# A change to a kernel

A Trainium2 kernel in Tile. Each change is traced through the code before it is run; then its result is given, and at the end why.

## The inputs

From the reference program:

~~~python
D_MODEL = 1024
BATCH = 1
SEQ = 512
DEPTH = 1
DEC_BATCH = 8
DEC_SEQ = 4
PAST_LEN = 1024
PAGE_SIZE = 128
A_HEADS = 8
A_HEAD_DIM = 64
A_WIDTH = A_HEADS * A_HEAD_DIM
B_HEADS = 4
B_KEY_DIM = 128
B_VAL_DIM = 128
B_KEY_WIDTH = B_HEADS * B_KEY_DIM
B_WIDTH = B_HEADS * B_VAL_DIM
MIX_WIDTH = A_WIDTH + B_WIDTH
PROJ_SPLITS = (A_WIDTH, A_WIDTH, A_WIDTH, B_KEY_WIDTH, B_KEY_WIDTH, B_WIDTH, B_WIDTH)
IN_WIDTH = 3 * A_WIDTH + 2 * B_KEY_WIDTH + 2 * B_WIDTH
MOBA_BLOCK = 256
MOBA_TOPK = 3
Q_CHUNK = 64
HG_CHUNK = 16
N_BUCKETS = 32
REL_MAX_DIST = 4096
D_FF = 2816
NORM_EPS = 1e-6
NEG_INF = -1e30
kernel_name = 'hymba_moba_hgrn2_macaron_step'
_drawn_inputs = setup_inputs
def setup_inputs(seed: int = 0) -> dict:
    key = jax.random.key(seed)
    ks = jax.random.split(key, 24)
    n_pages = PAST_LEN // PAGE_SIZE
    n_used = DEC_BATCH * n_pages
    n_phys = n_used + n_used // 4
    def nrm(k, shape, scale):
        return scale * jax.random.normal(k, shape, jnp.float32)
    def gain(k, shape):
        return 1.0 + 0.02 * jax.random.normal(k, shape, jnp.float32)
    page_table = jax.random.permutation(ks[5], n_phys)[:n_used].reshape(DEC_BATCH, n_pages).astype(jnp.int32)
    return {
        'x_prompt': nrm(ks[0], (BATCH, SEQ, D_MODEL), 1.0),
        'x_sample': nrm(ks[1], (DEC_BATCH, DEC_SEQ, D_MODEL), 1.0),
        'cache_k': nrm(ks[2], (DEPTH, n_phys, PAGE_SIZE, A_HEADS, A_HEAD_DIM), 1.0),
        'cache_v': nrm(ks[3], (DEPTH, n_phys, PAGE_SIZE, A_HEADS, A_HEAD_DIM), 1.0),
        'state_hgrn': nrm(ks[4], (DEPTH, DEC_BATCH, B_HEADS, B_KEY_DIM, B_VAL_DIM), 0.5),
        'page_table': page_table,
        'rel_bias_table': nrm(ks[6], (N_BUCKETS, A_HEADS), 0.5),
        'lb_logits': nrm(ks[7], (DEPTH + 1, B_KEY_WIDTH), 1.0),
        'ffn1_norm': gain(ks[8], (DEPTH, D_MODEL)),
        'ffn1_gate': nrm(ks[9], (DEPTH, D_MODEL, D_FF), D_MODEL ** -0.5),
        'ffn1_up': nrm(ks[10], (DEPTH, D_MODEL, D_FF), D_MODEL ** -0.5),
        'ffn1_down': nrm(ks[11], (DEPTH, D_FF, D_MODEL), D_FF ** -0.5),
        'mix_norm': gain(ks[12], (DEPTH, D_MODEL)),
        'w_in': nrm(ks[13], (DEPTH, D_MODEL, IN_WIDTH), D_MODEL ** -0.5),
        'q_norm': gain(ks[14], (DEPTH, A_HEAD_DIM)),
        'k_norm': gain(ks[15], (DEPTH, A_HEAD_DIM)),
        'hgrn_out_norm': gain(ks[16], (DEPTH, B_WIDTH)),
        'w_out': nrm(ks[17], (DEPTH, MIX_WIDTH, D_MODEL), MIX_WIDTH ** -0.5),
        'ffn2_norm': gain(ks[18], (DEPTH, D_MODEL)),
        'ffn2_gate': nrm(ks[19], (DEPTH, D_MODEL, D_FF), D_MODEL ** -0.5),
        'ffn2_up': nrm(ks[20], (DEPTH, D_MODEL, D_FF), D_MODEL ** -0.5),
        'ffn2_down': nrm(ks[21], (DEPTH, D_FF, D_MODEL), D_FF ** -0.5),
    }
def setup_inputs(seed=0):
    import zlib
    import numpy as np
    out = dict(_drawn_inputs(seed))
    spreads = {}
    factors = {'ffn1_norm': 6.325,
     'q_norm': 200.0,
     'k_norm': 26.833,
     'hgrn_out_norm': 159.987,
     'ffn2_norm': 26.22,
     'rel_bias_table': 57.36,
     'cache_k': 3.148,
     'cache_v': 3.152}
    for name, (base, spread) in spreads.items():
        noise = np.random.default_rng([zlib.crc32(name.encode()), seed]).standard_normal(out[name].shape)
        drawn = base * np.exp(spread * noise) if base else spread * noise
        out[name] = __import__('jax').numpy.asarray(drawn.astype(out[name].dtype))
    for name, factor in factors.items():
        out[name] = (out[name] * factor).astype(out[name].dtype)
    return out
~~~

## The kernel

This version passes the check below. Parts that the changes do not touch are left out, as marked.

~~~python
from contextlib import ExitStack
import numpy as np
import concourse.bacc as bacc
import concourse.bass as bass
import concourse.tile as tile
from concourse import mybir
from concourse.bass_utils import run_bass_kernel_spmd
F32 = mybir.dt.float32
F32R = mybir.dt.float32r
I32 = mybir.dt.int32
U8 = mybir.dt.uint8
AF = mybir.ActivationFunctionType
ALU = mybir.AluOpType
AX = mybir.AxisListType
PSUM = bass.MemoryType.PSUM
DRAM = bass.MemoryType.DRAM
D = 1024
KD = D // 128
SEQ = 512
DB = 8
DS = 4
NS = DB * DS
T = SEQ + NS
HT = T // 2
FF = 2816
NFF = FF // 128
FGROUPS = ((0, 8), (8, 8), (16, 6))
AW = 512
HEADS = 8
HD = 64
BH = 4
PAST = 1024
PAGE = 128
NPHYS = 80
EPS = 1e-6
NEG = -1e30
SCALE = HD ** -0.5
COLS = {"qa": 0, "ka": 512, "va": 1024, "qb": 1536, "fb": 2048, "ib": 2560, "gb": 3072}
BUCKET_STARTS = (16, 23, 32, 46, 64, 91, 128, 182, 256, 363, 512, 725, 1024)
RLEN = 1155
RTOP = 1027
RWIN = 639
MAGIC = 1597463007.0
NZ = 4
MANUAL = True
IN_ORDER = [(n, int(j)) for n, j in (x.split(":") for x in (
# ... lines 47 to 76 left out
class Engine:
    BASE = {"dve": 0.07, "act": 0.1, "pool": 0.15}
    ELEM = {"dve": 1.04e-3, "act": 0.83e-3, "pool": 2.0e-3}
    def __init__(self, order, part, real):
        self.order, self.part, self.real = order, part, real
    @staticmethod
    def tensors(args, kw):
        for x in list(args) + list(kw.values()):
            t = getattr(x, "tensor", x)
            if hasattr(t, "name") and hasattr(x, "shape"):
                yield t.name
    @staticmethod
    def free(ap):
        n = 1
        for d in ap.shape[1:]:
            n *= d
        return n
    def __getattr__(self, op):
        real = getattr(self.real, op)
        def call(*args, **kw):
            r = real(*args, **kw)
            names = list(self.tensors(args, kw))
            if op == "dma_start":
                self.order.dma(self.part, 4 * args[1].shape[0] * self.free(args[1]), names)
            elif op == "indirect_dma_start":
                self.order.dma(self.part, 4 * args[0].shape[0] * self.free(args[0]),
                               names + [args[3].ap.tensor.name], 1.0)
            else:
                self.order.spend(self.part, self.cost(op, args, kw), names, op)
            return r
# ... lines 107 to 120 left out
class Order:
    def __init__(self):
        self.free = dict.fromkeys(("pe", "dve", "act", "pool", "sp", "dma"), 0.0)
        self.written, self.touched, self.slots = {}, {}, {}
        self.t = 0.0
        self.count = 0
        self.chains = []
    def born(self, pool, tag, bufs, name):
        q = self.slots.setdefault((id(pool), tag), [])
        if len(q) == bufs:
            old = q.pop(0)
            self.written[name] = self.touched[name] = self.touched.get(old, 0.0)
        q.append(name)
    def start(self, part, names):
        s = self.free[part]
        for i, n in enumerate(names):
            t = self.touched.get(n, 0.0) if i == 0 else self.written.get(n, 0.0)
            s = max(s, t + 0.1)
        return s
# ... lines 140 to 157 left out
    def dma(self, part, size, names, cost=0.06):
        s = self.start(part, names)
        self.free[part] = s + cost
        e = max(self.free["dma"], s + cost + 1.5) + size / 330e3
        self.free["dma"] = e
        for n in names:
            self.touched[n] = max(e, self.touched.get(n, 0.0))
        self.written[names[0]] = e + 0.3
    def spawn(self, gen, prio=0):
        self.count += 1
        c = {"gen": gen, "ready": self.t, "prio": prio, "wait": None, "n": self.count}
        self.chains.append(c)
    def step(self, c):
        self.t = c["ready"]
        try:
            c["wait"] = next(c["gen"])
        except StopIteration:
            self.chains.remove(c)
        c["ready"] = self.t
    def run(self, backbone):
        wait, done = None, False
        def able(c):
            return c["wait"] is None or c["wait"]()
        while not done or self.chains:
            now = self.free["pe"]
            ready = [c for c in self.chains if able(c)]
            due = [c for c in ready if c["ready"] <= now]
            if due:
                self.step(min(due, key=lambda c: (c["prio"], c["n"])))
            elif not done and (wait is None or wait()):
                self.t = 0.0
                try:
# ... lines 190 to 192 left out
            else:
                assert ready, "every chain waits for another"
                c = min(ready, key=lambda c: c["ready"])
                self.free["pe"] = max(now, c["ready"])
                self.step(c)
class Core:
    def __init__(self, nc, order):
        self.tensor = Engine(order, "pe", nc.tensor)
        self.vector = Engine(order, "dve", nc.vector)
        self.scalar = Engine(order, "act", nc.scalar)
        self.gpsimd = Engine(order, "pool", nc.gpsimd)
        self.sync = Engine(order, "sp", nc.sync)
        self.allow_non_contiguous_dma = nc.allow_non_contiguous_dma
class Build:
    def __init__(self, tc, a, o, ctx):
        self.tc, self.a, self.o, self.ctx = tc, a, o, ctx
        self.order = Order()
        self.nc = Core(tc.nc, self.order)
        self.n = 0
    def tl(self, pool, shape, tag, dt=F32, bufs=1):
        self.n += 1
        t = pool.tile(list(shape), dt, name=f"{tag}_{self.n}", tag=tag, bufs=bufs)
        self.order.born(pool, tag, bufs, t.name)
        return t
    def mm2(self):
        return self.tl(self.ps, [128, 2, 512], "mm", bufs=2)
    def sm(self):
        return self.tl(self.ps, [128, 512], "sm", bufs=4)
    @staticmethod
    def halves(x):
        return x.rearrange("p (h t) -> p h t", h=2)
    @staticmethod
    def tiles(x):
        return x.rearrange("p (i c) -> p i c", i=4)
    def weight_blocks(self):
        a, out = self.a, []
        def block(m, r0, nk, c0):
            out.append((m[r0:r0 + 128 * nk, c0:c0 + 128], nk))
        def ffn(p):
            for g0, ng in FGROUPS:
                for f in range(g0, g0 + ng):
                    block(a[p + "_gate"][0], 0, KD, 128 * f)
                    block(a[p + "_up"][0], 0, KD, 128 * f)
                for m in range(KD):
                    block(a[p + "_down"][0], 128 * g0, ng, 128 * m)
        ffn("ffn1")
        for n, j in IN_ORDER:
            block(a["w_in"][0], 0, KD, COLS[n] + 128 * j)
        for m in range(KD):
            block(a["w_out"][0], 0, KD, 128 * m)
        ffn("ffn2")
        return out
    def w_dma(self):
        if self.w_loaded < len(self.blocks):
            src, nk = self.blocks[self.w_loaded]
            raw = self.tl(self.wp, [128, 8, 128], "raw", bufs=2)
            self.nc.sync.dma_start(raw[:, :nk], src.rearrange("(k p) m -> p k m", p=128))
            self.w_raw.append((raw, nk))
            self.w_loaded += 1
    def w_split(self):
        if self.w_raw:
            nc = self.nc
            raw, nk = self.w_raw.pop(0)
            hi = self.tl(self.wp, [128, 8, 128], "whi", F32R, bufs=2)
            lo = self.tl(self.wp, [128, 8, 128], "wlo", F32R, bufs=2)
            nc.scalar.copy(hi[:, :nk], raw[:, :nk])
            nc.vector.tensor_tensor(lo[:, :nk], raw[:, :nk], hi[:, :nk].bitcast(F32), op=ALU.subtract)
            self.w_ready.append((hi, lo))
    def weights_start(self):
        self.blocks = self.weight_blocks()
        self.w_loaded, self.w_raw, self.w_ready = 0, [], []
        self.w_dma()
        self.w_dma()
    def next_w(self):
        if not self.w_ready:
            self.w_split()
            self.w_dma()
        w = self.w_ready.pop(0)
        self.w_split()
        self.w_dma()
        return w
    def gemm(self, ps, x, nk):
        nc = self.nc
        hi, lo = self.next_w()
        for k in range(nk):
            xh, xl = x[k]
            for i, (ww, xx) in enumerate(((hi, xh), (hi, xl), (lo, xh))):
                for h in range(2):
                    nc.tensor.matmul(ps[:, h, :HT], ww[:, k], xx[:, h * HT:(h + 1) * HT],
                                     start=k == 0 and i == 0, stop=k == nk - 1 and i == 2)
            yield
    def split_x(self, src, k, scale):
        nc = self.nc
        hi = self.tl(self.xp, [128, T], f"xh{k}", F32R)
        lo = self.tl(self.xp, [128, T], f"xl{k}", F32R)
        if scale is None:
            nc.scalar.copy(hi, src)
            nc.vector.tensor_tensor(lo, src, hi.bitcast(F32), op=ALU.subtract)
        else:
            nc.scalar.activation(hi, src, AF.Identity, scale=scale)
            nc.vector.scalar_tensor_tensor(lo, src, scale, hi.bitcast(F32), op0=ALU.mult, op1=ALU.subtract)
        return hi, lo
    def rsqrt(self, src, scale, n, tag):
        nc = self.nc
        v = self.tl(self.sp, [128, n], "v_" + tag)
        nc.vector.tensor_scalar(v, src, scale, EPS, op0=ALU.mult, op1=ALU.add)
        yi = self.tl(self.sp, [128, n], "y_" + tag, I32, bufs=2)
        t = self.tl(self.sp, [128, n], "t_" + tag)
        nc.vector.tensor_scalar(yi, v.bitcast(I32), 1, None, op0=ALU.logical_shift_right)
        nc.vector.tensor_scalar(yi, yi, -1.0, MAGIC, op0=ALU.mult, op1=ALU.add)
        y = yi.bitcast(F32)
        for _ in range(3):
            nc.vector.tensor_tensor(t, y, y, op=ALU.mult)
            nc.vector.scalar_tensor_tensor(t, t, -0.5, v, op0=ALU.mult, op1=ALU.mult)
            nc.vector.scalar_tensor_tensor(y, t, 1.5, y, op0=ALU.add, op1=ALU.mult)
        return y
    TOK0 = (0, 128, 256, 384, T - 128)
    def norm_add(self, m, x):
        nc = self.nc
        if m == 0:
            self.sq = self.tl(self.sp, [128, T], "sqsum")
            nc.scalar.activation(self.sq, x, AF.Square)
        else:
            s = self.tl(self.sp, [128, T], "sq1", bufs=2)
            nc.scalar.activation(s, x, AF.Square)
            nc.gpsimd.tensor_tensor(self.sq, self.sq, s, op=ALU.add)
    def norm(self):
        nc = self.nc
        self.R = None
        yield
        pa, pb = self.sm(), self.sm()
        for i, t0 in enumerate(self.TOK0):
            p = pa[:, 128 * i:128 * i + 128] if i < 4 else pb[:, :128]
            nc.tensor.matmul(p, self.sq[:, t0:t0 + 128], self.ones, start=True, stop=True)
        v = self.tl(self.sp, [128, 5], "nv")
        nc.vector.tensor_copy(v[:, :4], self.tiles(pa)[:, :, 0])
        nc.vector.tensor_copy(v[:, 4:], pb[:, :1])
        r = self.rsqrt(v, 1.0 / D, 5, "n")
        yield
        pa, pb = self.sm(), self.sm()
        for i in range(5):
            p = pa[:, 128 * i:128 * i + 128] if i < 4 else pb[:, :128]
            nc.tensor.matmul(p, r[:, i:i + 1].to_broadcast([128, 128]), self.ident, start=True, stop=True)
        R = self.tl(self.sp, [128, T], "R")
        nc.vector.tensor_copy(R[:, :SEQ], pa)
        nc.scalar.copy(R[:, SEQ:], pb[:, 96:128])
        self.R = R
    def have_R(self):
        return self.R is not None
    def ffn(self, pool, x, xg, done, aside=None):
        nc = self.nc
        for g0, ng in FGROUPS:
            hs = []
            for f in range(g0, g0 + ng):
                pg = self.mm2()
                yield from self.gemm(pg, xg, KD)
                yield self.have_R
                t = self.tl(pool, [128, T], "t_g", bufs=2)
                nc.vector.tensor_tensor(self.halves(t), pg[:, :, :HT], self.halves(self.R), op=ALU.mult)
                s = self.tl(pool, [128, T], "t_s", bufs=2)
                nc.scalar.activation(s, t, AF.Silu)
                nc.vector.tensor_tensor(s, s, self.R, op=ALU.mult)
                pu = self.mm2()
                yield from self.gemm(pu, xg, KD)
                h = self.tl(pool, [128, T], "t_h", bufs=2)
                nc.vector.tensor_tensor(self.halves(h), pu[:, :, :HT], self.halves(s), op=ALU.mult)
                hi = self.tl(pool, [128, T], f"hh{f - g0}", F32R)
# ... lines 360 to 372 left out
    def setup(self):
        nc, a, ctx, tc = self.nc, self.a, self.ctx, self.tc
        self.cp = ctx.enter_context(tc.tile_pool(name="const", bufs=1))
        self.sp = ctx.enter_context(tc.tile_pool(name="small", bufs=1))
        self.wp = ctx.enter_context(tc.tile_pool(name="weights", bufs=1))
        self.xp = ctx.enter_context(tc.tile_pool(name="xg", bufs=1))
        self.ps = ctx.enter_context(tc.tile_pool(name="psum", bufs=1, space=PSUM))
        self.dp = ctx.enter_context(tc.tile_pool(name="scratch", bufs=1, space=DRAM))
        fc = self.cp.tile([128, 142], F32, name="fc")
        nc.sync.dma_start(fc, a["fconst"])
        self.ident = fc[:, :128]
# ... lines 384 to 386 left out
        self.ones = self.cp.tile([128, 128], F32, name="ones")
        nc.vector.memset(self.ones, 1.0)
        self.gains = self.cp.tile([128, 3, KD], F32, name="gains")
    def small_loads(self, rp):
        nc, a = self.nc, self.a
        self.lm = self.cp.tile([128, 7, 64], U8, name="lm")
        self.lmi = rp.tile([128, 7, 64], I32, name="lmi")
        nc.sync.dma_start(self.lmi, a["lmask"].rearrange("p (l c) -> p l c", l=7))
        with nc.allow_non_contiguous_dma(reason="small vectors laid over partitions"):
            self.qkg = self.cp.tile([128, 2], F32, name="qkg")
            for i, n in enumerate(("k_norm", "q_norm")):
                for h in range(2):
                    nc.sync.dma_start(self.qkg[64 * h:64 * h + 64, i:i + 1], a[n].rearrange("l d -> d l"))
            self.gkrow = self.cp.tile([128, 2, HD], F32, name="gkrow")
            for h in range(2):
                nc.sync.dma_start(self.gkrow[:, h], bass.AP(tensor=a["k_norm"].tensor, offset=a["k_norm"].offset,
                                                            ap=[[0, 128], [1, HD]]))
            self.hgain = self.cp.tile([128, BH], F32, name="hgain")
            nc.sync.dma_start(self.hgain, a["hgrn_out_norm"].rearrange("l (h v) -> v (l h)", h=BH))
            self.lbl = self.cp.tile([128, 2, BH], F32, name="lbl")
            for i in range(2):
                nc.sync.dma_start(self.lbl[:, i], a["lb_logits"][i].rearrange("(h k) -> k h", h=BH))
            self.pt = self.cp.tile([128, DB], I32, name="pt")
            for j in range(PAST // PAGE):
                src = a["page_table"]
                nc.sync.dma_start(self.pt[16 * j:16 * j + 16],
                                  bass.AP(tensor=src.tensor, offset=src.offset + j, ap=[[0, 16], [8, DB]]))
        self.ic = self.cp.tile([128, 5], I32, name="ic")
        nc.sync.dma_start(self.ic, a["iconst"])
        self.tab = rp.tile([33, HEADS], F32, name="tab")
        nc.vector.memset(self.tab[32:33], NEG)
        nc.sync.dma_start(self.tab[:32], a["rel_bias_table"])
        self.oh = rp.tile([33, RLEN], F32, name="oh")
        nc.sync.dma_start(self.oh, a["onehot"])
        self.rs = rp.tile([HEADS, RLEN], F32, name="rsb")
    def small_setup(self):
# ... lines 423 to 425 left out
        mx = self.cp.tile([128, BH], F32, name="lbmax")
# ... lines 427 to 429 left out
        nc.scalar.activation(lbl, lbl, AF.Exp)
        nc.vector.tensor_tensor(mx, lbl[:, 0], lbl[:, 1], op=ALU.add)
        nc.vector.reciprocal(mx, mx)
        fs = self.cp.tile([128, 3, BH], F32, name="fscale")
        nc.vector.scalar_tensor_tensor(fs[:, 0], lbl[:, 1], 0.5, mx, op0=ALU.mult, op1=ALU.mult)
        nc.vector.tensor_scalar(fs[:, 1], fs[:, 0], -1.0, 1.0, op0=ALU.mult, op1=ALU.add)
        nc.vector.tensor_scalar(fs[:, 2], fs[:, 0], -1.0, None, op0=ALU.mult)
        self.fs = fs
        self.idx = self.cp.tile([128, DB, 4], I32, name="idx")
        for q in range(4):
            nc.vector.scalar_tensor_tensor(self.idx[:, :, q], self.pt, 64.0,
                                           self.ic[:, q:q + 1].to_broadcast([128, DB]), op0=ALU.mult, op1=ALU.add)
        for c0 in range(0, RLEN, 512):
            n = min(512, RLEN - c0)
            p = self.sm()
            nc.tensor.matmul(p[:HEADS, :n], self.tab, self.oh[:, c0:c0 + n], start=True, stop=True)
            nc.vector.tensor_copy(self.rs[:, c0:c0 + n], p[:HEADS, :n])
        rd = self.dp.tile([HEADS, RLEN], F32, name="rbias")
        nc.sync.dma_start(rd, self.rs)
        self.rp = self.dp.tile([HEADS, 128, RWIN], F32, name="rprompt")
        nc.sync.dma_start(self.rp, bass.AP(tensor=rd.tensor, offset=rd.offset + RLEN - RWIN,
                                           ap=[[RLEN, HEADS], [0, 128], [1, RWIN]]))
        self.rq = self.dp.tile([HEADS, DS, RLEN], F32, name="rsample")
        nc.sync.dma_start(self.rq, bass.AP(tensor=rd.tensor, offset=rd.offset,
                                           ap=[[RLEN, HEADS], [0, DS], [1, RLEN]]))
    def load_x(self, p, x):
        nc, a = self.nc, self.a
        xs = []
        for i in range(4):
            t = p.tile([128, D], F32, name=f"xin{i}")
            nc.sync.dma_start(t, a["x_prompt"][0, 128 * i:128 * i + 128])
            xs.append(t)
        s = p.tile([NS, D], F32, name="xins")
        nc.sync.dma_start(s, a["x_sample"].rearrange("b t d -> (b t) d"))
        with nc.allow_non_contiguous_dma(reason="gains over partitions"):
            for i, n in enumerate(("ffn1_norm", "mix_norm", "ffn2_norm")):
                nc.scalar.dma_start(self.gains[:, i], a[n].rearrange("l (k p) -> p (l k)", p=128))
        self.weights_start()
        pss = self.sm()
        for k in range(KD):
            nc.tensor.transpose(pss[:, NS * k:NS * k + NS], s[:, 128 * k:128 * k + 128], self.ident[:NS, :NS])
        xg = []
        for k in range(KD):
            ps = self.sm()
            for i in range(4):
                nc.tensor.transpose(ps[:, 128 * i:128 * i + 128], xs[i][:, 128 * k:128 * k + 128], self.ident)
            nc.vector.tensor_copy(x[k][:, :SEQ], ps)
            nc.vector.tensor_copy(x[k][:, SEQ:], pss[:, NS * k:NS * k + NS])
            xg.append(self.split_x(x[k], k, self.gains[:, 0, k:k + 1]))
            self.norm_add(k, x[k])
        return xg
    def ffn1(self, xspill):
        nc = self.nc
        with self.tc.tile_pool(name="ffn1", bufs=1) as pool, self.tc.tile_pool(name="relb", bufs=1) as rp:
            x = [pool.tile([128, T], F32, name=f"x{k}") for k in range(KD)]
            with self.tc.tile_pool(name="xin", bufs=1) as p:
                xg = self.load_x(p, x)
            self.order.spawn(self.norm())
            self.R = None
            self.small_loads(rp)
            out = []
            def done(m):
                out.append(self.split_x(x[m], m, self.gains[:, 1, m:m + 1]))
                self.norm_add(m, x[m])
                nc.sync.dma_start(xspill[m], x[m])
            yield from self.ffn(pool, x, xg, done, self.small_setup)
        self.R = None
        self.order.spawn(self.norm())
        self.xg = out
    def project(self, pool, tag, scale=None, bufs=1):
        nc = self.nc
        ps = self.mm2()
        yield from self.gemm(ps, self.xg, KD)
        yield self.have_R
        z = self.tl(pool, [128, T], tag, bufs=bufs)
        if scale is None:
            nc.vector.tensor_tensor(self.halves(z), ps[:, :, :HT], self.halves(self.R), op=ALU.mult)
        else:
            nc.vector.scalar_tensor_tensor(self.halves(z), ps[:, :, :HT], scale, self.halves(self.R),
                                           op0=ALU.mult, op1=ALU.mult)
        return z
    def to_tokens(self, z, dst, dst_s, eng=None):
        nc = self.nc
        ps, p2 = self.sm(), self.sm()
        for i in range(4):
            nc.tensor.transpose(ps[:, 128 * i:128 * i + 128], z[:, 128 * i:128 * i + 128], self.ident)
        nc.tensor.transpose(p2[:NS, :128], z[:, SEQ:], self.ident)
        nc.scalar.copy(dst, self.tiles(ps))
        nc.vector.tensor_copy(dst_s, p2[:NS, :128])
    def pair_qk(self, j, zk, zq):
        nc, mp = self.nc, self.mp
        yield
        p1, p2, p3 = self.sm(), self.sm(), self.sm()
        for z, p in ((zk, p1), (zq, p2)):
            for i in range(4):
                nc.tensor.transpose(p[:, 128 * i:128 * i + 128], z[:, 128 * i:128 * i + 128], self.ident)
        nc.tensor.transpose(p3[:, :128], zk[:, T - 128:], self.ident)
        nc.tensor.transpose(p3[:, 128:256], zq[:, T - 128:], self.ident)
        ms = self.tl(self.sp, [128, 20], "ms_qk")
        for p, n, c in ((p1, 512, 0), (p3, 256, 16), (p2, 512, 8)):
            sq = self.tl(self.sp, [128, T], "sq1", bufs=2)
            nc.scalar.activation(sq[:, :n], p[:, :n], AF.Square)
            nc.vector.tensor_reduce(ms[:, c:c + n // HD], sq[:, :n].rearrange("p (c d) -> p c d", d=HD),
                                    axis=AX.X, op=ALU.add)
        kt = self.tl(mp, [128, 5, 128], "kt")
        nc.scalar.copy(kt[:, :4], self.tiles(p1))
        nc.scalar.copy(kt[:, 4], p3[:, :128])
        qn = self.tl(mp, [128, T], "qn", bufs=2)
        nc.scalar.activation(qn, zq, AF.Identity, scale=self.qkg[:, 1:2])
        r = self.rsqrt(ms, 1.0 / HD, 20, "qk")
        rq = self.tl(mp, [128, 8], "rq", bufs=2)
# ... lines 541 to 547 left out
        yield
        p1, p2, p3 = self.sm(), self.sm(), self.sm()
        for i in range(4):
            nc.tensor.transpose(p1[:, 128 * i:128 * i + 128], kt[:, i], self.ident)
# ... lines 552 to 556 left out
        nc.scalar.activation(kn, p1, AF.Identity, scale=self.qkg[:, 0:1])
# ... lines 558 to 571 left out
    def pair_v(self, j, z):
        nc, mp = self.nc, self.mp
        yield
        vt = self.tl(mp, [128, 4, 128], "vt", bufs=2)
        self.to_tokens(z, vt, self.vs[:, 128 * j:128 * j + 128])
        nc.sync.dma_start(self.o["v_prompt"][0, 0].rearrange("(i p) h d -> p i (h d)", p=128)
                          [:, :, 128 * j:128 * j + 128], vt)
        self.vts[j] = vt
        self.nv += 1
        self.z_free += 1
        if self.nv == 4:
            nc.sync.dma_start(self.o["v_sample"][0].rearrange("b t h d -> (b t) (h d)"), self.vs)
    def bias_load(self, j):
        for hh in range(2):
            B = self.tl(self.mp, [128, 512], f"bias{hh}", bufs=self.NBIAS)
            self.nc.sync.dma_start(B, bass.AP(tensor=self.rp.tensor,
                                              offset=self.rp.offset + (2 * j + hh) * 128 * RWIN + 127,
                                              ap=[[RWIN - 1, 128], [1, 512]]))
            self.bias[2 * j + hh] = B
# ... lines 591 to 630 left out
    def prompt_pair(self, j):
        yield lambda: self.nqk > j and self.nv > j and self.done_prompt >= j
        for i in range(4):
            self.order.spawn(self.prompt_tile(j, i), 1)
        yield lambda: self.ntile[j] == 4
        if j + self.NBIAS < 4:
            self.bias_load(j + self.NBIAS)
        self.done_prompt += 1
    def sample_setup(self):
        nc, mp = self.nc, self.mp
        self.KS = mp.tile([128, 4, NS], F32, name="KS")
        self.QB = mp.tile([128, DB * 32 + 24], F32, name="QB")
        nc.gpsimd.memset(self.QB, 0.0)
        self.vs = mp.tile([NS, 512], F32, name="vs")
        self.AS = mp.tile([128, 4, NS], F32, name="AS")
        sb = mp.tile([128, PAST + DS], F32, name="sbias")
        nat = self.tl(mp, [128, PAST + NS], "SC", bufs=2)
        nc.gpsimd.memset(nat, 0.0)
        for h in range(HEADS):
            r0 = 32 * (h // 2) + 4 * (h % 2)
            nc.sync.dma_start(nat[r0:r0 + 4, :PAST + DS],
                              bass.AP(tensor=self.rq.tensor, offset=self.rq.offset + h * DS * RLEN + 3,
                                      ap=[[RLEN - 1, DS], [1, PAST + DS]]))
        nc.gpsimd.tensor_copy(sb[:, :PAST].rearrange("p (i q) -> p i q", i=8),
                              nat[:, :PAST].rearrange("p (q i) -> p i q", i=8))
        nc.gpsimd.tensor_copy(sb[:, PAST:], nat[:, PAST:PAST + DS])
        self.sbias = sb
    def gather(self, src, b, q, tag, bufs):
        t = self.tl(self.mp, [128, 1024], tag, bufs=bufs)
        rows = src[0].rearrange("n (r s) h d -> (n r) (s h d)", s=2)
        self.nc.gpsimd.indirect_dma_start(t, None, rows,
                                          bass.IndirectOffsetOnAxis(ap=self.idx[:, b, q:q + 1], axis=0))
        return t.rearrange("p (s c) -> p s c", s=2)
    def load_k(self, b, q):
        self.kq[b, q] = self.gather(self.a["cache_k"], b, q, "K", self.NK)
    def load_v(self, b, q):
        self.vq[b, q] = self.gather(self.a["cache_v"], b, q, "V", self.NV)
    @staticmethod
    def ahead(b, q, n):
        x = 4 * b + q + n
        return (x // 4, x % 4) if x < 4 * DB else None
    def sample_scores(self, b):
        nc, mp = self.nc, self.mp
        SC = self.tl(mp, [128, PAST + NS], "SC", bufs=2)
        G = self.tl(mp, [128, 5, 4], "G", bufs=2)
        for q in range(4):
            K = self.kq.pop((b, q))
            KT = self.tl(mp, [128, 4, 2, 128], "KT", bufs=self.NKT)
# ... lines 679 to 691 left out
            S = self.sm()[:, :256]
# ... lines 693 to 706 left out
    def sample_rest(self, b):
        nc, mp = self.nc, self.mp
        SC, G = self.scored.pop(b)
# ... lines 710 to 728 left out
        PT = self.tl(mp, [128, 8 * 32 + 24], "PT")
        nc.gpsimd.memset(PT[:, 256:], 0.0)
        PO = self.tl(mp, [NS, 32 + 24], "PO")
# ... lines 732 to 739 left out
        ps = self.sm()
# ... lines 741 to 748 left out
        for q in range(4):
            V = self.vq.pop((b, q))
# ... lines 751 to 770 left out
        self.rest_done = b + 1
    def samples_scores(self):
        yield lambda: self.nqk == 4
        for b in range(DB):
            if b >= 2:
                yield lambda b=b: self.soft_done >= b - 1
            yield from self.sample_scores(b)
            yield
    def samples_rest(self):
        for b in range(DB):
            yield lambda b=b: b in self.scored and self.nv == 4
            yield from self.sample_rest(b)
            yield
    def hgrn_head(self, h, zf, zq, zi):
# ... lines 785 to 796 left out
        V = self.tl(mp, [128, 4, 128], "hV")
# ... lines 798 to 803 left out
        def lr(x, n, w):
            v = x[:, :n].rearrange("p (m two w) -> p m two w", two=2, w=w)
            return v[:, :, 0], v[:, :, 1]
        def prepare(lv):
            w = 1 << lv
            n = T if lv < 2 else SEQ
            if lv == 0:
                KH = k
            else:
                KH = self.tl(mp, [128, T], "hkh", bufs=2)
# ... lines 814 to 817 left out
            QH = self.tl(mp, [128, T // 2], "hqh", bufs=2)
# ... lines 819 to 826 left out
        at = self.tl(mp, [128, 4, 128], "at")
# ... lines 828 to 835 left out
        ps, p2 = self.sm(), self.sm()
# ... lines 837 to 844 left out
        for lv in range(9):
            w = 1 << lv
            KH, QH = hold
# ... lines 848 to 876 left out
            else:
                for i in range(2):
                    nc.tensor.matmul(ps[:, 256 * i:256 * i + 256], KH[:, 128 * i:128 * i + 128], QH[:, :256],
                                     start=True, stop=True)
                nc.scalar.copy(b256, ps.rearrange("p (i j c) -> p i j c", i=2, j=2))
            yield
        po, pos = self.sm(), self.sm()
        for g in range(2):
            for part in range(2):
                for c in range(4):
                    b = 4 * g + c
                    x, y = (qp, s0[g][:, c]) if part == 0 else (ats, Vs)
                    nc.tensor.matmul(pos[32 * c:32 * c + 32, 128 * g:128 * g + 128], x[:, DS * b:DS * b + 32], y,
                                     start=part == 0, stop=part == 1)
        oS = self.tl(mp, [128, 2, 128], "oS")
        nc.scalar.copy(oS, pos[:, :256].rearrange("p (g v) -> p g v", g=2))
        for i in range(4):
            terms = [(at[:, i], V[:, i])]
            if i % 2:
                terms.append((b128[:, i // 2], V[:, i - 1]))
            if i >= 2:
                terms += [(b256[:, s, i - 2], V[:, s]) for s in range(2)]
            for n, (aa, vv) in enumerate(terms):
                nc.tensor.matmul(po[:, 128 * i:128 * i + 128], aa, vv, start=n == 0, stop=n == len(terms) - 1)
        ot = self.tl(mp, [128, 4, 128], "ot")
        ms = self.tl(mp, [128, 6], "ms")
        sq = self.tl(self.sp, [128, T], "sq1", bufs=2)
        nc.scalar.copy(ot, self.tiles(po))
        for i in range(4):
            nc.scalar.activation(sq[:, 128 * i:128 * i + 128], ot[:, i], AF.Square, accum_out=ms[:, i:i + 1])
# ... lines 907 to 914 left out
        nc.vector.tensor_tensor(oS, oS, r[:, 4:, None].to_broadcast([128, 2, 128]), op=ALU.mult)
        pend = pre[:, SEQ:].rearrange("p (b t) -> p b t", b=DB)[:, :, 3:4]
        yield
        ps = self.sm()
        for i in range(4):
            nc.tensor.matmul(ps[:, :128], kt[:, i], V[:, i], start=i == 0, stop=i == 3)
        sf = self.tl(mp, [128, 128], "sf")
        nc.scalar.copy(sf, ps[:, :128])
        nc.sync.dma_start(self.o["state_prompt"][0, 0, h], sf)
        for g in range(2):
            vm = self.tl(mp, [NS, 4, 128], "hkt")
# ... lines 926 to 928 left out
            nc.gpsimd.tensor_tensor(s, s, pend[:, 4 * g:4 * g + 4].to_broadcast([128, 4, 128]), op=ALU.mult)
            yield
            if g == 0:
                p1, p2 = self.sm(), self.sm()
                for i in range(4):
                    nc.tensor.transpose(p1[:, 128 * i:128 * i + 128], ot[:, i], self.ident)
                for i in range(2):
                    nc.tensor.transpose(p2[:, 128 * i:128 * i + 128], oS[:, i], self.ident)
                gn, rec = self.hgain[:, h:h + 1], self.rec[h]
                rs = rec[:, SEQ:].rearrange("p (b t) -> p b t", b=DB)
                x = p2[:, :256].rearrange("p (b x) -> p b x", b=DB)[:, :, :DS]
                if h in self.rec_set:
                    nc.vector.scalar_tensor_tensor(rec[:, :SEQ], p1, gn, rec[:, :SEQ], op0=ALU.mult, op1=ALU.mult)
                    nc.vector.scalar_tensor_tensor(rs, x, gn, rs, op0=ALU.mult, op1=ALU.mult)
                else:
                    nc.scalar.activation(rec[:, :SEQ], p1, AF.Identity, scale=gn)
                    nc.vector.tensor_scalar(rs, x, gn, None, op0=ALU.mult)
                self.rec_set.add(h)
            ps = self.sm()
            nc.tensor.matmul(ps, kts, vm.rearrange("p b v -> p (b v)"), start=True, stop=True)
            nc.vector.tensor_tensor(s, s, ps.rearrange("p (b v) -> p b v", b=4), op=ALU.add)
            nc.sync.dma_start(self.o["state_sample"][0, 4 * g:4 * g + 4, h].rearrange("b k v -> k b v"), s)
        self.heads_done = h + 1
    def gate(self, j, z):
        nc = self.nc
        first = j not in self.rec_set
        t = self.rec[j] if first else self.tl(self.sp, [128, T], "sq1", bufs=2)
        nc.scalar.activation(t, z, AF.Tanh)
        nc.vector.scalar_tensor_tensor(t, t, 1.0, z, op0=ALU.add, op1=ALU.mult)
        if not first:
            nc.vector.tensor_tensor(self.rec[j], self.rec[j], t, op=ALU.mult)
        self.rec_set.add(j)
    def heads(self):
        for h in range(BH):
            yield lambda h=h: h in self.zs
            yield from self.hgrn_head(h, *self.zs.pop(h))
            yield
    NBIAS, NK, NV, NKT = 1, 2, 4, 1
    def mix(self):
        nc = self.nc
        with self.tc.tile_pool(name="mix", bufs=1) as mp:
            self.mp = mp
            self.attn = [mp.tile([128, T], F32, name=f"attn{j}") for j in range(4)]
            self.rec = [mp.tile([128, T], F32, name=f"rec{j}") for j in range(4)]
            self.pair, self.vts, self.bias, self.kq, self.vq = {}, {}, {}, {}, {}
            self.scored, self.zs = {}, {}
            self.ntile = [0] * 4
            self.nqk = self.nv = self.done_prompt = self.soft_done = self.rest_done = 0
            self.heads_done = 0
            self.rec_set = set()
            self.z_used, self.z_free = 0, 0
            self.sample_setup()
            for j in range(self.NBIAS):
                self.bias_load(j)
            spawn = self.order.spawn
            for j in range(4):
                spawn(self.prompt_pair(j), 1)
            for i in range(self.NK):
                self.load_k(i // 4, i % 4)
            for i in range(self.NV):
                self.load_v(i // 4, i % 4)
            spawn(self.heads(), 0)
            spawn(self.samples_rest(), 2)
            spawn(self.samples_scores(), 3)
            zp = {}
            for n, j in IN_ORDER:
                if n == "gb":
                    yield lambda: self.z_used - self.z_free < NZ
                    z = yield from self.project(mp, "z", 0.5, bufs=NZ)
                    self.z_used += 1
                    self.z_free += 1
                    self.gate(j, z)
                    continue
                if n in ("ka", "va"):
                    yield lambda j=j: j < 2 or self.done_prompt >= j - 1
                if n != "gb":
                    yield lambda: self.z_used - self.z_free < NZ
                z = yield from self.project(mp, "z", 0.5 if n in ("fb", "qb") else None, bufs=NZ)
                self.z_used += 1
                zp[n, j] = z
                if n == "qa":
                    c = self.order.spawn(self.pair_qk(j, zp["ka", j], z), 0)
                elif n == "va":
                    self.order.spawn(self.pair_v(j, z), 0)
                elif n == "ib":
                    self.zs[j] = (zp["fb", j], zp["qb", j], z)
            yield lambda: self.rest_done == DB and self.heads_done == BH and self.done_prompt == 4
            for j in range(4):
                nc.vector.tensor_copy(self.attn[j][:, SEQ:], self.AS[:, j])
            self.mixed = [self.split_x(self.attn[k] if k < 4 else self.rec[k - 4], k, None) for k in range(8)]
    def ffn2(self, xspill):
        nc = self.nc
        with self.tc.tile_pool(name="ffn2", bufs=1) as pool:
            x = [pool.tile([128, T], F32, name=f"y{k}") for k in range(KD)]
            for k in range(KD):
                nc.sync.dma_start(x[k], xspill[k])
            for m in range(KD):
                ps = self.mm2()
                yield from self.gemm(ps, self.mixed, KD)
                nc.vector.tensor_tensor(self.halves(x[m]), ps[:, :, :HT], self.halves(x[m]), op=ALU.add)
                self.norm_add(m, x[m])
            xg = [self.split_x(x[m], m, self.gains[:, 2, m:m + 1]) for m in range(KD)]
            self.R = None
            self.order.spawn(self.norm())
            out = self.o["y_prompt"][0].rearrange("(i p) d -> p i d", p=128)
            out_s = self.o["y_sample"].rearrange("b t d -> (b t) d")
            def store(m):
                yield
                y = self.tl(pool, [128, 4, 128], "yt", bufs=2)
                ys = self.tl(pool, [NS, 128], "ys", bufs=2)
                self.to_tokens(x[m], y, ys)
                nc.sync.dma_start(out[:, :, 128 * m:128 * m + 128], y)
                nc.sync.dma_start(out_s[:, 128 * m:128 * m + 128], ys)
                self.stored += 1
            self.stored = 0
            yield from self.ffn(pool, x, xg, lambda m: self.order.spawn(store(m)))
            yield lambda: self.stored == KD
    def run(self):
        self.setup()
        xspill = [self.dp.tile([128, T], F32, name=f"xs{k}") for k in range(KD)]
        def backbone():
            yield from self.ffn1(xspill)
            yield from self.mix()
            yield from self.ffn2(xspill)
        if MANUAL:
            with self.tc.manual_schedule():
                self.order.run(backbone())
        else:
            self.order.run(backbone())
OUTPUTS = {
    "y_prompt": (1, SEQ, D), "y_sample": (DB, DS, D),
    "k_prompt": (1, 1, SEQ, HEADS, HD), "v_prompt": (1, 1, SEQ, HEADS, HD),
    "state_prompt": (1, 1, BH, 128, 128),
    "k_sample": (1, DB, DS, HEADS, HD), "v_sample": (1, DB, DS, HEADS, HD),
    "state_sample": (1, DB, BH, 128, 128),
}
def kernel(**inputs):
# ... lines 1066 to 1069 left out
    a = {n: nc.dram_tensor(n, list(v.shape), mybir.dt.from_np(v.dtype), kind="ExternalInput").ap()
         for n, v in arrays.items()}
    o = {n: nc.dram_tensor(n, list(s), F32, kind="ExternalOutput").ap() for n, s in OUTPUTS.items()}
    with tile.TileContext(nc) as tc, ExitStack() as ctx:
        Build(tc, a, o, ctx).run()
    nc.finalize()
# ... lines 1076 to 1078 left out
~~~

## The check

Each version is built for the chip and then run in the instruction-level simulator with its race detector on. The run must end, and the outputs must be finite and agree with the reference within bounds. A version can fail by a data race, a semaphore race, a deadlock, NaN or inf, wrong values, a read of memory that it has not written, or a refusal by the build. The simulator fills memory that was never written with NaN and refuses most reads of bytes that still belong to an earlier tile. Tile gives a tile its slot at its first write; tiles of one tag take their slots in the order in which the code first writes them, while other ready work may be reordered; a deadlock over slots is found when the kernel is built.

## Change 1, to the kernel above

~~~diff
--- before.py
+++ after.py
@@ -271,20 +271,23 @@
         self.w_split()
         self.w_dma()
         return w
-    def gemm(self, ps, x, nk):
-        nc = self.nc
-        hi, lo = self.next_w()
-        for k in range(nk):
-            xh, xl = x[k]
-            for i, (ww, xx) in enumerate(((hi, xh), (hi, xl), (lo, xh))):
-                for h in range(2):
-                    nc.tensor.matmul(ps[:, h, :HT], ww[:, k], xx[:, h * HT:(h + 1) * HT],
-                                     start=k == 0 and i == 0, stop=k == nk - 1 and i == 2)
+    def gemm_unit(self, ps, w, k, x, first, last):
+        nc = self.nc
+        (hi, lo), (xh, xl) = w, x
+        for i, (ww, xx) in enumerate(((hi, xh), (hi, xl), (lo, xh))):
+            for h in range(2):
+                nc.tensor.matmul(ps[:, h, :HT], ww[:, k], xx[:, h * HT:(h + 1) * HT],
+                                 start=first and i == 0, stop=last and i == 2)
+    def gemm(self, ps, x, nk, order=None):
+        w = self.next_w()
+        ks = order or range(nk)
+        for n, k in enumerate(ks):
+            self.gemm_unit(ps, w, k, x[k], n == 0, n == nk - 1)
             yield
-    def split_x(self, src, k, scale):
-        nc = self.nc
-        hi = self.tl(self.xp, [128, T], f"xh{k}", F32R)
-        lo = self.tl(self.xp, [128, T], f"xl{k}", F32R)
+    def split_x(self, src, k, scale, pool=None):
+        nc = self.nc
+        hi = self.tl(pool or self.xp, [128, T], f"xh{k}", F32R)
+        lo = self.tl(pool or self.xp, [128, T], f"xl{k}", F32R)
         if scale is None:
             nc.scalar.copy(hi, src)
             nc.vector.tensor_tensor(lo, src, hi.bitcast(F32), op=ALU.subtract)
@@ -454,28 +457,36 @@
                                            ap=[[RLEN, HEADS], [0, DS], [1, RLEN]]))
     def load_x(self, p, x):
         nc, a = self.nc, self.a
-        xs = []
-        for i in range(4):
-            t = p.tile([128, D], F32, name=f"xin{i}")
-            nc.sync.dma_start(t, a["x_prompt"][0, 128 * i:128 * i + 128])
-            xs.append(t)
+        gr = p.tile([3 * KD, 128], F32, name="grow")
+        for i, n in enumerate(("ffn1_norm", "mix_norm", "ffn2_norm")):
+            nc.scalar.dma_start(gr[KD * i:KD * i + KD], a[n].rearrange("l (k p) -> (l k) p", p=128))
         s = p.tile([NS, D], F32, name="xins")
-        nc.sync.dma_start(s, a["x_sample"].rearrange("b t d -> (b t) d"))
-        with nc.allow_non_contiguous_dma(reason="gains over partitions"):
-            for i, n in enumerate(("ffn1_norm", "mix_norm", "ffn2_norm")):
-                nc.scalar.dma_start(self.gains[:, i], a[n].rearrange("l (k p) -> p (l k)", p=128))
-        self.weights_start()
+        nc.scalar.dma_start(s, a["x_sample"].rearrange("b t d -> (b t) d"))
+        xin = p.tile([128, 4, D], F32, name="xin")
+        src = a["x_prompt"][0].rearrange("(i p) d -> p i d", p=128)
+        for c in range(0, D, 256):
+            nc.sync.dma_start(xin[:, :, c:c + 256], src[:, :, c:c + 256])
+            if c == 0:
+                self.weights_start()
+        g = self.sm()
+        nc.tensor.transpose(g[:, :3 * KD], gr, self.ident[:3 * KD, :3 * KD])
+        nc.vector.tensor_copy(self.gains.rearrange("p a k -> p (a k)"), g[:, :3 * KD])
         pss = self.sm()
         for k in range(KD):
             nc.tensor.transpose(pss[:, NS * k:NS * k + NS], s[:, 128 * k:128 * k + 128], self.ident[:NS, :NS])
+        for k in range(KD):
+            nc.scalar.copy(x[k][:, SEQ:], pss[:, NS * k:NS * k + NS])
         xg = []
         for k in range(KD):
             ps = self.sm()
             for i in range(4):
-                nc.tensor.transpose(ps[:, 128 * i:128 * i + 128], xs[i][:, 128 * k:128 * k + 128], self.ident)
-            nc.vector.tensor_copy(x[k][:, :SEQ], ps)
-            nc.vector.tensor_copy(x[k][:, SEQ:], pss[:, NS * k:NS * k + NS])
+                nc.tensor.transpose(ps[:, 128 * i:128 * i + 128], xin[:, i, 128 * k:128 * k + 128], self.ident)
+            if k % 2:
+                nc.vector.tensor_copy(x[k][:, :SEQ], ps)
+            else:
+                nc.scalar.copy(x[k][:, :SEQ], ps)
             xg.append(self.split_x(x[k], k, self.gains[:, 0, k:k + 1]))
+        for k in range(KD):
             self.norm_add(k, x[k])
         return xg
     def ffn1(self, xspill):
@@ -944,6 +955,7 @@
                     nc.scalar.activation(rec[:, :SEQ], p1, AF.Identity, scale=gn)
                     nc.vector.tensor_scalar(rs, x, gn, None, op0=ALU.mult)
                 self.rec_set.add(h)
+                self.recd.add(h)
             ps = self.sm()
             nc.tensor.matmul(ps, kts, vm.rearrange("p b v -> p (b v)"), start=True, stop=True)
             nc.vector.tensor_tensor(s, s, ps.rearrange("p (b v) -> p b v", b=4), op=ALU.add)
@@ -958,11 +970,19 @@
         if not first:
             nc.vector.tensor_tensor(self.rec[j], self.rec[j], t, op=ALU.mult)
         self.rec_set.add(j)
+        self.gated.add(j)
     def heads(self):
         for h in range(BH):
             yield lambda h=h: h in self.zs
             yield from self.hgrn_head(h, *self.zs.pop(h))
             yield
+    def split_mixed(self, parts):
+        nc = self.nc
+        for ready, k in parts:
+            yield ready
+            if k < 4:
+                nc.vector.tensor_copy(self.attn[k][:, SEQ:], self.AS[:, k])
+            self.mixed[k] = self.split_x(self.attn[k] if k < 4 else self.rec[k - 4], k, None)
     NBIAS, NK, NV, NKT = 1, 2, 4, 1
     def mix(self):
         nc = self.nc
@@ -975,7 +995,7 @@
             self.ntile = [0] * 4
             self.nqk = self.nv = self.done_prompt = self.soft_done = self.rest_done = 0
             self.heads_done = 0
-            self.rec_set = set()
+            self.rec_set, self.gated, self.recd = set(), set(), set()
             self.z_used, self.z_free = 0, 0
             self.sample_setup()
             for j in range(self.NBIAS):
@@ -1012,22 +1032,35 @@
                     self.order.spawn(self.pair_v(j, z), 0)
                 elif n == "ib":
                     self.zs[j] = (zp["fb", j], zp["qb", j], z)
-            yield lambda: self.rest_done == DB and self.heads_done == BH and self.done_prompt == 4
-            for j in range(4):
-                nc.vector.tensor_copy(self.attn[j][:, SEQ:], self.AS[:, j])
-            self.mixed = [self.split_x(self.attn[k] if k < 4 else self.rec[k - 4], k, None) for k in range(8)]
+            self.mixed = {}
+            parts = [(lambda h=h: h in self.gated and h in self.recd, 4 + h) for h in range(3)]
+            parts += [(lambda: self.rest_done == DB and self.done_prompt == 4, j) for j in range(4)]
+            parts += [(lambda: 3 in self.gated and 3 in self.recd, 7)]
+            self.order.spawn(self.split_mixed(parts), 1)
+            self.wo = [(m, self.mm2(), self.next_w()) for m in range(2)]
+            for n, (_, k) in enumerate(parts):
+                yield lambda n=n: len(self.mixed) > n
+                for m, ps, w in self.wo:
+                    self.gemm_unit(ps, w, k, self.mixed[k], n == 0, n == 7)
+                    yield
+            yield lambda: self.heads_done == BH
+            self.mix_order = [k for _, k in parts]
     def ffn2(self, xspill):
         nc = self.nc
         with self.tc.tile_pool(name="ffn2", bufs=1) as pool:
             x = [pool.tile([128, T], F32, name=f"y{k}") for k in range(KD)]
             for k in range(KD):
                 nc.sync.dma_start(x[k], xspill[k])
+            xg = []
             for m in range(KD):
-                ps = self.mm2()
-                yield from self.gemm(ps, self.mixed, KD)
+                if m < 2:
+                    ps = self.wo[m][1]
+                else:
+                    ps = self.mm2()
+                    yield from self.gemm(ps, self.mixed, KD, self.mix_order)
                 nc.vector.tensor_tensor(self.halves(x[m]), ps[:, :, :HT], self.halves(x[m]), op=ALU.add)
+                xg.append(self.split_x(x[m], m, self.gains[:, 2, m:m + 1], pool))
                 self.norm_add(m, x[m])
-            xg = [self.split_x(x[m], m, self.gains[:, 2, m:m + 1]) for m in range(KD)]
             self.R = None
             self.order.spawn(self.norm())
             out = self.o["y_prompt"][0].rearrange("(i p) d -> p i d", p=128)
~~~

### Trace

1. The diff in its own order.
 - `gemm_unit`/`gemm`: the matmul body is factored out, with `first`/`last` flags and an optional `order` of k. It touches tags `mm`, `whi`, `wlo`.
 - `split_x`: optional pool for tags `xh{k}`, `xl{k}`.
 - `load_x`: gains load as rows `grow` [24,128] and are transposed in PSUM. `xin` is one [128,4,1024] tile filled by four DMAs, `x_sample` moves to the ACT queue, the copies alternate between ACT and DVE, and `norm_add` runs in a later loop.
 - `hgrn_head`/`gate`: the sets `recd` and `gated` are added.
 - `split_mixed`: a new chain that writes `self.mixed[k]` part by part.
 - `mix`: the joint wait and split go. Two `mm` tiles and two weight pairs are taken up front in `self.wo`, and units are then issued as parts become ready.
 - `ffn2`: m = 0, 1 use the finished `wo` tiles. The later `xg` splits go to the ffn2 pool, inside the loop.

2. `gemm` with flags. For `order=None`, nk=8: n=0 gives first, n=7 gives last; start only at i=0, stop only at i=2. For nk=6, last falls at n=5. For `mix_order` = [4,5,6,0,1,2,3,7], `ww[:, k]` and `x[k]` use the same k, so the sum is a permutation. Each h of `ps[:, h, :HT]` is its own 2 KiB bank: 272 fp32 = 1088 bytes. The groups do not share a bank, so interleaving m=0 and m=1 clears no other group's bits. This closes on the bank split.

3. `load_x`. `gr` rows 0–7, 8–15, 16–23 are written by three DMAs, all before the transpose. The transpose of [24,128] with a 24×24 identity gives [128,24]. Flattening `self.gains` [128,3,8] gives column 8a+k, and row 8i+k of `gr` holds gain i, block k, so they match. `xin` columns c..c+255 are written for c=0,256,512,768, and k=0 reads 0..127, k=7 reads 896..1023: all written. `x[k][:, SEQ:]` comes from `pss` columns 32k..32k+31, at most 256 columns. ACT and DVE may both read PSUM. `sm` has four slots: `g`, `pss` and rotating `ps`; the last `pss` reader is issued before the x loop. Nothing is held across a blocked writer.

4. Does moving `norm_add` behind the splits lose anything? `self.sq` is born at m=0 and added for m=1..7 before `spawn(self.norm())`. The values are the same. Closed.

5. `split_mixed`. Part 4 (h=0) waits for both `gated` and `recd`. `recd.add(h)` follows the two `rec` writes, and `gated.add(j)` follows all gate writes, so both contributions precede the split in program order. For k<4, `done_prompt == 4` and `rest_done == DB` precede the copy of `self.AS[:, k]`. The tags `xh{k}`/`xl{k}` in `xp` have one buffer, last read by the projections of `self.xg`. The loop over `IN_ORDER` has issued every projection before `split_mixed` is spawned, so their readers come earlier. Closed.

6. Weight slots. `whi` and `wlo` have `bufs=2`. Steady state of `next_w`: `w_ready` holds one pair on entry. It pops that, then `self.w_split()` allocates and writes another. In the passing `gemm`, call n pops pair n (slot n mod 2) and splits pair n+1 into the slot of pair n−1. The matmuls of n−1 have all been issued earlier in the code, so the write waits only on issued PE work.

7. The new line is `self.wo = [(m, self.mm2(), self.next_w()) for m in range(2)]`. Name the first two w_out pairs W0, W1 and the third W2.
 - Entry: `w_ready` = [W0], W0 in slot 0; slot 1 holds the last projection's pair.
 - m=0: pop W0; `w_split` writes W1 in slot 1, whose old readers are already issued. `w_raw` stays at two entries, since six more w_out blocks and ffn2 remain.
 - m=1: pop W1; `w_split` then allocates W2 and emits `nc.scalar.copy(hi[:, :nk], raw[:, :nk])` and the DVE subtract.
 W2 is a third tile under a two-slot tag. Slot 0 still belongs to W0, and no matmul on W0 has been emitted at all.

8. Can W0 be released before W2's write? A release depends on every accessor of a tile. W0's readers are the `gemm_unit` calls for m=0, from n=0 (k=4) to n=7 (k=7), all emitted after the list is built. So the ACT copy for W2 waits for the last m=0 unit.

9. Can those units run while ACT and DVE sit at W2's split? Unit n=0 reads `self.mixed[4]`. Its `hi` is written by `nc.scalar.copy(hi, src)` and its `lo` by a DVE subtract in `split_mixed`. That chain is spawned before `self.wo`, but `spawn` is followed by no yield before the list is built, and `split_mixed` is a generator that runs nothing until the scheduler steps it. Its ACT copies are therefore emitted after W2's copy. The cycle is: W2 copy on ACT → release of W0 → m=0 matmuls on PE → `mixed[k]` copies on ACT, behind the W2 copy.

10. Does reordering break the cycle? `MANUAL = True`, and `run` wraps the emission in `tc.manual_schedule()`, which by its name and the hand-made `Order` keeps the emitted order. The Trainium skill states that the ScalarE and VectorE queues are strict FIFO, so a copy queued behind a waiting one cannot pass it. A freely reordering scheduler could place `split_mixed` first, since W2 is not needed by it, but this kernel does not use that mode. Nor can the wait be met by unfinished mixer work, because even the last unit, k=7, needs a later ACT split. Left-out parts of the chains cannot supply these readers.

11. Remaining places. `mm` has two slots, both held by `wo` until ffn2's adds for m=0, 1; m=2 takes a tile after the m=0 add is emitted. Whether a left-out chain calls `mm2` in between is not visible. Space in ffn2: y 17408, t_g/t_s/t_h 13056, hh and hl (the latter presumed) 34816, yt 4096, ys 1024, new xg 34816, xp 34816, weights 24576: 164608 bytes, with roughly 9 KiB of known large small-pool tiles beside it. That is far below about 208 KiB. The pool argument is needed because `mixed` stays live, and it separates the two sets properly.

12. Weighing. The gains transpose, flags, part order and split sources all hold. The fault is the look-ahead in the second `next_w`: three weight pairs are required over two slots, with the third written ahead of all readers of the first, in a fixed order. It is met on every schedule this build can emit, before any value is computed, and a slot deadlock is reported at build time. The forecast is a deadlock.

Verdict before the run: it deadlocks (chance of passing: 4 in 100).

### Result

The version deadlocked.

~~~text
DeadlockException: Deadlock detected!
Tile whi_1413_9408 (needed by I-9410, InstTensorCopy from kernel.py::97) is waiting for a slot of tag 'whi' of pool 'weights' (bufs=2); all of that tag's slots are held by whi_1392_9266, whi_1409_9401.
Tile raw_1415_9412 (needed by I-9413, InstDMACopy from kernel.py::97) is waiting for a slot of tag 'raw' of pool 'weights' (bufs=2); all of that tag's slots are held by raw_1394_9270, raw_1411_9405.
If the tiles on a line above must be live at the same time, raise bufs= for their tag or give some of them another tag.
  line 1106, in kernel: with tile.TileContext(nc) as tc, ExitStack() as ctx:
~~~

## Trying a fix

Steps 7 to 9 found it: whi_1392 is W0, whi_1409 W1, whi_1413 W2; raw_1415 waits for raw_1394, which W2's blocked split reads. The second take must skip its look-ahead; a third slot would cost 8 KiB.

~~~diff
--- before.py
+++ after.py
@@ -264,11 +264,12 @@
         self.w_dma()
         self.w_dma()
-    def next_w(self):
+    def next_w(self, ahead=True):
         if not self.w_ready:
             self.w_split()
             self.w_dma()
         w = self.w_ready.pop(0)
-        self.w_split()
-        self.w_dma()
+        if ahead:
+            self.w_split()
+            self.w_dma()
         return w
     def gemm_unit(self, ps, w, k, x, first, last):
@@ -1038,5 +1039,5 @@
             parts += [(lambda: 3 in self.gated and 3 in self.recd, 7)]
             self.order.spawn(self.split_mixed(parts), 1)
-            self.wo = [(m, self.mm2(), self.next_w()) for m in range(2)]
+            self.wo = [(m, self.mm2(), self.next_w(m == 0)) for m in range(2)]
             for n, (_, k) in enumerate(parts):
                 yield lambda n=n: len(self.mixed) > n
~~~

W0 and W1 then fill the two slots. At m=2 in ffn2, next_w finds w_ready empty, splits W2 and then W3 after all readers of W0 and W1 are emitted; the raw order stays the same. No space is added. The remaining risk is a left-out chain that takes an mm tile while wo holds both slots, which would deadlock; printed chains take sm tiles, so a pass is likely. Chance of passing: 77 in 100.

The patched version passed the check.

The run confirms that the patch cures the slot deadlock within the check; the patched version was not run on a chip. The left-out chains that the forecast feared for `mm` caused no deadlock. Given up are W2's early split and the raw load behind it at m=1; both move to m=2 in `ffn2`. The early `wo` tiles stay. Apart from the `self.wo` line, the printed code calls `next_w` only in `gemm`.

## Why change 1 failed

The rule is that a tile under a full tag waits until every accessor of an earlier tile has finished, so those accessors may not stand behind its own write. It comes from the message and Tile's slot handling; that a copy cannot pass a waiting one in the ScalarE queue comes from the Trainium skill.

Before the change, plain `gemm` used the same look-ahead safely, because each pair's matmuls were emitted before the next call to `next_w`.

On a chip. The build stops while the instructions are being ordered, so no program exists and nothing reaches a chip.

The trace in hindsight. The trace's forecast of a deadlock was right, and by the true cause. Steps 7 to 9 decided it and hold. Step 10 inferred from its name and the hand-made `Order` that `manual_schedule` keeps the emitted order; its remark about a freely reordering scheduler was not run. Step 11 presumed `hl` and left open whether an unseen chain calls `mm2`. The patched version keeps both early `mm` tiles and the ffn2 pool and passes, so neither doubt stands in the check. The trace did not foresee the `raw` line.

To carry over. When a change holds several tiles of a rotating tag before emitting their readers, count the look-ahead allocation inside the helper as well. Held tiles plus the one written ahead must fit in `bufs`, unless all accessors of the tile whose slot is needed can finish without waiting for the write ahead.
